# Earlier load of the RWKV LoRA weights, a reordered key-normalisation loop, and added keys computed on GpSimd

A Trainium2 kernel in raw Bass, reviewed for correctness before it was run.

## The reference

~~~python
import jax
import jax.numpy as jnp
from jax import lax
import numpy as np
D_MODEL = 1024
BATCH = 1
SEQ = 512
DEPTH = 2
HEAD_DIM = 64
N_HEADS_A = D_MODEL // HEAD_DIM // 2
N_GROUPS_B = D_MODEL // HEAD_DIM // 2
WIDTH_A = N_HEADS_A * HEAD_DIM
WIDTH_B = N_GROUPS_B * HEAD_DIM
MIX_WIDTH = WIDTH_A + WIDTH_B
MIX_IN_WIDTH = 3 * WIDTH_A + 2 * WIDTH_B
DILATED_PATTERNS = ((128, 1), (512, 4), (2048, 16))
SGU_CHUNK = 128
RWKV_HEADS = D_MODEL // HEAD_DIM
D_DECAY_LORA = 64
D_AAA_LORA = 64
D_MV_LORA = 32
D_GATE_LORA = 160
RWKV_GN_EPS = 64e-5
N_EXPERTS = 16
N_EXPERT_GROUPS = 4
EXPERTS_PER_GROUP = N_EXPERTS // N_EXPERT_GROUPS
TOP_K = 2
D_EXPERT = 256
N_EVEN = (DEPTH + 1) // 2
N_ODD = DEPTH // 2
RMS_EPS = 1e-6
kernel_name = 'hybrid_dilated_sgu_rwkv7_grouped_moe'
def _rmsnorm(x):
    xf = x.astype(jnp.float32)
    return (xf * lax.rsqrt(jnp.mean(xf * xf, axis=-1, keepdims=True) + RMS_EPS)).astype(x.dtype)
def _ada(c_act, w, b):
    shift, scale, gate = jnp.split(c_act @ w + b, 3, axis=-1)
    return shift[:, None], scale[:, None], gate[:, None]
def _from_sub(t, S, L):
    B, R = t.shape[0], t.shape[1]
    rest = t.shape[4:]
    t = t.reshape((B, R, -1) + rest)[:, :, :L]
    return jnp.swapaxes(t, 1, 2).reshape((B, L * R) + rest)[:, :S]
def _dilated_branch(q, k, v, dilation, span):
    B, S, H, Dh = q.shape
    L = -(-S // dilation)
    n_blk = -(-L // span)
    Lp = n_blk * span
    def to_sub(t):
        t = jnp.pad(t, ((0, 0), (0, L * dilation - S), (0, 0), (0, 0)))
        t = jnp.swapaxes(t.reshape(B, L, dilation, H, Dh), 1, 2)
        t = jnp.pad(t, ((0, 0), (0, 0), (0, Lp - L), (0, 0), (0, 0)))
        return t.reshape(B, dilation, n_blk, span, H, Dh)
    def with_prev(t):
        prev = jnp.pad(t, ((0, 0), (0, 0), (1, 0), (0, 0), (0, 0), (0, 0)))[:, :, :-1]
        return jnp.concatenate([prev, t], axis=3)
    qb = to_sub(q)
    kw = with_prev(to_sub(k))
    vw = with_prev(to_sub(v))
    s = jnp.einsum('brnqhd,brnkhd->brnhqk', qb, kw).astype(jnp.float32) * (Dh ** -0.5)
    q_pos = jnp.arange(span)[:, None] + span
    k_pos = jnp.arange(2 * span)[None, :]
    dist = q_pos - k_pos
    band = (dist >= 0) & (dist <= span)
    no_prev = (jnp.arange(n_blk)[:, None, None] == 0) & (k_pos[None] < span)
    valid = band[None] & ~no_prev
    s = jnp.where(valid[:, None], s, -jnp.inf)
    m = jnp.max(s, axis=-1, keepdims=True)
    p = jnp.exp(s - m)
    den = jnp.sum(p, axis=-1, keepdims=True)
    o = jnp.einsum('brnhqk,brnkhd->brnhqd', p, vw.astype(jnp.float32)) / den
    lse = (m + jnp.log(den))[..., 0]
    o = jnp.swapaxes(o, 3, 4)
    lse = jnp.swapaxes(lse, 3, 4)
    return _from_sub(o, S, L), _from_sub(lse, S, L)
def _dilated_attention(q, k, v):
    outs, lses = [], []
    for window, dilation in DILATED_PATTERNS:
        o, lse = _dilated_branch(q, k, v, dilation, window // dilation)
        outs.append(o)
        lses.append(lse)
    wts = jax.nn.softmax(jnp.stack(lses), axis=0)
    o = jnp.sum(wts[..., None] * jnp.stack(outs), axis=0)
    return o.astype(q.dtype)
def _spatial_gating(u, z, norm_g, w_s, b_s):
    B, S, _ = u.shape
    u = jax.nn.gelu(u, approximate=False)
    z = _rmsnorm(jax.nn.gelu(z, approximate=False)) * norm_g
    zc = z.reshape(B, S // SGU_CHUNK, SGU_CHUNK, N_GROUPS_B, HEAD_DIM)
    causal = jnp.tril(jnp.ones((SGU_CHUNK, SGU_CHUNK), dtype=bool))
    w = jnp.where(causal, w_s, 0)
    mixed = jnp.einsum('gij,bcjgd->bcigd', w, zc) + b_s.T[:, :, None]
    return u * mixed.reshape(B, S, WIDTH_B)
def _even_mixer(h, w_in, w_out, sgu_norm_g, sgu_w, sgu_b):
    B, S, _ = h.shape
    proj = h @ w_in
    q, k, v, u, z = jnp.split(proj, [WIDTH_A, 2 * WIDTH_A, 3 * WIDTH_A, 3 * WIDTH_A + WIDTH_B], axis=-1)
    heads = lambda t: t.reshape(B, S, N_HEADS_A, HEAD_DIM)
    o_a = _dilated_attention(heads(q), heads(k), heads(v)).reshape(B, S, WIDTH_A)
    o_b = _spatial_gating(u, z, sgu_norm_g, sgu_w, sgu_b)
    return jnp.concatenate([o_a, o_b], axis=-1) @ w_out
def _wkv7(r, w_log, k, v, a, b):
    B, T, H, N = r.shape
    f32 = jnp.float32
    decay = jnp.exp(-jnp.exp(w_log.astype(f32)))
    seq = tuple(jnp.moveaxis(t.astype(f32), 1, 0) for t in (r, decay, k, v, a, b))
    def step(state, inp):
        r_t, w_t, k_t, v_t, a_t, b_t = inp
        sa = jnp.einsum('bhvk,bhk->bhv', state, a_t)
        state = (state * w_t[:, :, None, :] + sa[..., None] * b_t[:, :, None, :]
                 + v_t[..., None] * k_t[:, :, None, :])
        return state, jnp.einsum('bhvk,bhk->bhv', state, r_t)
    _, y = lax.scan(step, jnp.zeros((B, H, N, N), f32), seq)
    return jnp.moveaxis(y, 0, 1)
def _rwkv7_time_mix(h, v_first, vres, mu, w_rkv, w_o, w0, w1, w2, a0, a1, a2,
                    g1, g2, k_k, k_a, r_k, ln_w, ln_b):
    B, T, C = h.shape
    H, N = RWKV_HEADS, HEAD_DIM
    xx = jnp.pad(h, ((0, 0), (1, 0), (0, 0)))[:, :-1] - h
    xr, xw, xk, xv, xa, xg = [h + xx * mu[i] for i in range(6)]
    r = xr @ w_rkv[0]
    k = xk @ w_rkv[1]
    v = xv @ w_rkv[2]
    w = -jax.nn.softplus(-(w0 + jnp.tanh(xw @ w1) @ w2)) - 0.5
    if vres is None:
        v_first = v
    else:
        v0, v1, v2 = vres
        v = v + (v_first - v) * jax.nn.sigmoid(v0 + (xv @ v1) @ v2)
    a = jax.nn.sigmoid(a0 + (xa @ a1) @ a2)
    g = jax.nn.sigmoid(xg @ g1) @ g2
    heads = lambda t: t.reshape(B, T, H, N)
    kk = heads(k * k_k).astype(jnp.float32)
    kk = kk / jnp.maximum(jnp.linalg.norm(kk, axis=-1, keepdims=True), 1e-12)
    k = k * (1 + (a - 1) * k_a)
    rh, kh, vh, ah = heads(r), heads(k), heads(v), heads(a).astype(jnp.float32)
    y = _wkv7(rh, heads(w), kh, vh, -kk, kk * ah)
    mean = jnp.mean(y, axis=-1, keepdims=True)
    var = jnp.mean(jnp.square(y - mean), axis=-1, keepdims=True)
    y = ((y - mean) * lax.rsqrt(var + RWKV_GN_EPS)).reshape(B, T, C).astype(h.dtype)
    y = y * ln_w + ln_b
    y = y + (jnp.sum(rh * kh * r_k, axis=-1, keepdims=True) * vh).reshape(B, T, C)
    return (y * g) @ w_o, v_first
def _moe(h, router_w, router_b, w1, w3, w2):
    B, S, D = h.shape
    t = h.reshape(-1, D)
    n_tok = t.shape[0]
    s = jax.nn.sigmoid(t.astype(jnp.float32) @ router_w.astype(jnp.float32))
    sel = (s + router_b.astype(jnp.float32)).reshape(n_tok, N_EXPERT_GROUPS, EXPERTS_PER_GROUP)
    group_score = jnp.sum(lax.top_k(sel, TOP_K)[0], axis=-1)
    g_idx = jnp.argmax(group_score, axis=-1)
    in_group = sel[jnp.arange(n_tok), g_idx]
    _, local = lax.top_k(in_group, TOP_K)
    e_idx = g_idx[:, None] * EXPERTS_PER_GROUP + local
    wts = jnp.take_along_axis(s, e_idx, axis=1)
    wts = wts / jnp.sum(wts, axis=-1, keepdims=True)
    gates = jnp.sum(jax.nn.one_hot(e_idx, N_EXPERTS, dtype=jnp.float32) * wts[..., None], axis=1)
    gates = gates.astype(t.dtype)
    y = jnp.zeros_like(t)
    for e in range(N_EXPERTS):
        hid = jax.nn.silu(t @ w1[e]) * (t @ w3[e])
        y = y + gates[:, e:e + 1] * (hid @ w2[e])
    return y.reshape(B, S, D)
def setup_inputs(seed: int = 0) -> dict:
    key = jax.random.key(seed)
    ks = iter(jax.random.split(key, 48))
    nrm = lambda shape, scale: jax.random.normal(next(ks), shape, jnp.float32) * scale
    D = D_MODEL
    inp = {}
    inp['x'] = nrm((BATCH, SEQ, D), 1.0)
    inp['c'] = nrm((BATCH, D), 1.0)
    inp['ada_w'] = nrm((DEPTH, 2, D, 3 * D), 0.5 * D ** -0.5)
    inp['ada_b'] = nrm((DEPTH, 2, 3 * D), 0.02)
    inp['mix_w_in'] = nrm((N_EVEN, D, MIX_IN_WIDTH), D ** -0.5)
    inp['mix_w_out'] = nrm((N_EVEN, MIX_WIDTH, D), MIX_WIDTH ** -0.5)
    inp['sgu_norm_g'] = 1.0 + nrm((N_EVEN, WIDTH_B), 0.05)
    inp['sgu_w'] = nrm((N_EVEN, N_GROUPS_B, SGU_CHUNK, SGU_CHUNK), SGU_CHUNK ** -0.5)
    inp['sgu_b'] = 1.0 + nrm((N_EVEN, N_GROUPS_B, SGU_CHUNK), 0.1)
    inp['rwkv_mu'] = jax.random.uniform(next(ks), (N_ODD, 6, D), jnp.float32)
    inp['rwkv_w_rkv'] = nrm((N_ODD, 3, D, D), D ** -0.5)
    inp['rwkv_w_o'] = nrm((N_ODD, D, D), D ** -0.5)
    inp['rwkv_w0'] = jax.random.uniform(next(ks), (N_ODD, D), jnp.float32, -6.5, -1.5)
    inp['rwkv_w1'] = nrm((N_ODD, D, D_DECAY_LORA), D ** -0.5)
    inp['rwkv_w2'] = nrm((N_ODD, D_DECAY_LORA, D), 0.1 * D_DECAY_LORA ** -0.5)
    inp['rwkv_a0'] = nrm((N_ODD, D), 0.1)
    inp['rwkv_a1'] = nrm((N_ODD, D, D_AAA_LORA), D ** -0.5)
    inp['rwkv_a2'] = nrm((N_ODD, D_AAA_LORA, D), D_AAA_LORA ** -0.5)
    inp['rwkv_v0'] = 1.0 + nrm((N_ODD - 1, D), 0.1)
    inp['rwkv_v1'] = nrm((N_ODD - 1, D, D_MV_LORA), D ** -0.5)
    inp['rwkv_v2'] = nrm((N_ODD - 1, D_MV_LORA, D), D_MV_LORA ** -0.5)
    inp['rwkv_g1'] = nrm((N_ODD, D, D_GATE_LORA), D ** -0.5)
    inp['rwkv_g2'] = nrm((N_ODD, D_GATE_LORA, D), D_GATE_LORA ** -0.5)
    inp['rwkv_k_k'] = 0.85 + nrm((N_ODD, D), 0.05)
    inp['rwkv_k_a'] = 1.0 + nrm((N_ODD, D), 0.05)
    inp['rwkv_r_k'] = nrm((N_ODD, RWKV_HEADS, HEAD_DIM), 0.1)
    inp['rwkv_ln_w'] = 1.0 + nrm((N_ODD, D), 0.05)
    inp['rwkv_ln_b'] = nrm((N_ODD, D), 0.02)
    inp['router_w'] = nrm((D, N_EXPERTS), D ** -0.5)
    inp['router_b'] = nrm((N_EXPERTS,), 0.01)
    inp['moe_w1'] = nrm((DEPTH, N_EXPERTS, D, D_EXPERT), D ** -0.5)
    inp['moe_w3'] = nrm((DEPTH, N_EXPERTS, D, D_EXPERT), D ** -0.5)
    inp['moe_w2'] = nrm((DEPTH, N_EXPERTS, D_EXPERT, D), D_EXPERT ** -0.5)
    inp['final_norm_g'] = 1.0 + nrm((D,), 0.05)
    return inp
def reference(x, c, ada_w, ada_b, mix_w_in, mix_w_out, sgu_norm_g, sgu_w, sgu_b,
              rwkv_mu, rwkv_w_rkv, rwkv_w_o, rwkv_w0, rwkv_w1, rwkv_w2,
              rwkv_a0, rwkv_a1, rwkv_a2, rwkv_v0, rwkv_v1, rwkv_v2,
              rwkv_g1, rwkv_g2, rwkv_k_k, rwkv_k_a, rwkv_r_k, rwkv_ln_w, rwkv_ln_b,
              router_w, router_b, moe_w1, moe_w3, moe_w2, final_norm_g):
    c_act = jax.nn.silu(c)
    v_first = None
    for layer in range(DEPTH):
        i = layer // 2
        shift, scale, gate = _ada(c_act, ada_w[layer, 0], ada_b[layer, 0])
        h = _rmsnorm(x) * (1 + scale) + shift
        if layer % 2 == 0:
            y = _even_mixer(h, mix_w_in[i], mix_w_out[i], sgu_norm_g[i], sgu_w[i], sgu_b[i])
        else:
            vres = None if i == 0 else (rwkv_v0[i - 1], rwkv_v1[i - 1], rwkv_v2[i - 1])
            y, v_first = _rwkv7_time_mix(
                h, v_first, vres, rwkv_mu[i], rwkv_w_rkv[i], rwkv_w_o[i],
                rwkv_w0[i], rwkv_w1[i], rwkv_w2[i], rwkv_a0[i], rwkv_a1[i], rwkv_a2[i],
                rwkv_g1[i], rwkv_g2[i], rwkv_k_k[i], rwkv_k_a[i], rwkv_r_k[i],
                rwkv_ln_w[i], rwkv_ln_b[i])
        x = x + gate * y
        shift, scale, gate = _ada(c_act, ada_w[layer, 1], ada_b[layer, 1])
        h = _rmsnorm(x) * (1 + scale) + shift
        x = x + gate * _moe(h, router_w, router_b, moe_w1[layer], moe_w3[layer], moe_w2[layer])
    return _rmsnorm(x) * final_norm_g
_drawn_inputs = setup_inputs
def setup_inputs(seed=0):
    import zlib
    import numpy as np
    out = dict(_drawn_inputs(seed))
    spreads = {}
    factors = {'sgu_norm_g': 3.037,
     'rwkv_w1': 8.0,
     'rwkv_w2': 8.0,
     'rwkv_a0': 5.474,
     'rwkv_ln_w': 3.183,
     'rwkv_ln_b': 8.0}
    for name, (base, spread) in spreads.items():
        noise = np.random.default_rng([zlib.crc32(name.encode()), seed]).standard_normal(out[name].shape)
        drawn = base * np.exp(spread * noise) if base else spread * noise
        out[name] = jnp.asarray(drawn.astype(out[name].dtype))
    for name, factor in factors.items():
        out[name] = (out[name] * factor).astype(out[name].dtype)
    return out
~~~

## The kernel before

This version passed the check below.

Parts that the change does not touch are left out, as marked.

~~~python
from contextlib import ExitStack
import concourse.bass as bass
from concourse import mybir
from concourse.alu_op_type import AluOpType as ALU
F32 = mybir.dt.float32
I32 = mybir.dt.int32
ACT = mybir.ActivationFunctionType
AX = mybir.AxisListType.X
P = 128
D = 1024
S = 512
NB = S // P
KC = D // P
HD = 64
NHA = 8
WA = NHA * HD
NEXP, NGRP, EPG, DEXP = 16, 4, 4, 256
NADA = 4
SPAN = 128
EPS = 1e-6
GN_EPS = 64e-5
KAPPA = float(2.718281828459045 ** -0.5)
NEG = 1e30
MAX_ITEMS = 24
RING = 6
LONG = 2
def bank_plan():
# ... lines 28 to 59 left out
    for layer in range(2):
# ... lines 61 to 74 left out
        add("gate")
    return plan
def rwkv_plan(add):
    add("wl")
# ... lines 79 to 84 left out
    for c in range(KC + 1):
        if c < KC:
            add("k1")
            add("zw")
            add("za")
        if c:
            add("nrm")
# ... lines 92 to 113 left out
LEVELS = 6
def scan_steps():
    steps = [("cumulate", 0), ("exponents", 0), ("scale", 0)]
    for c in range(KC + 2):
# ... lines 118 to 154 left out
        while norm:
            take(norm)
    return steps
FILLED_TOGETHER = {
    "xT": ("xTa", "xTv"), "mod": ("vec", "mod"), "mixer_in": ("q", "k", "v", "u", "z"),
    "attention": ("score", "pT", "oT"), "gating": ("swT", "mix", "sT"),
    "rwkv_in": ("wl", "al", "gl", "v1", "r1", "k1", "zw", "za", "nrm"),
    "triangles": ("bkT", "bon", "sc", "lo", "X", "Tn", "Tt"), "walk": ("R", "U", "Y", "dS"), "rwkv_out": ("g", "yT"),
    "route": ("logit", "rank", "list"), "y": ("y",), "gate": ("gate",), "o": ("o",)}
EMPTIED_TOGETHER = {
    "mod_dve": ("vec", "mod"), "xT_act": ("xTa",), "xT_dve": ("xTv",), "mixer_in_act": ("k", "u", "z"),
    "mixer_in_dve": ("q", "v"), "mixer_act": ("pT", "oT", "swT", "sT"), "mixer_dve": ("score", "mix"), "o_dve": ("o",),
    "rwkv_in_act": ("wl", "al", "gl", "v1", "r1", "zw", "za"), "rwkv_in_dve": ("k1", "nrm"),
    "scan_act": ("bkT", "lo", "X", "Tn", "U", "Y"), "scan_dve": ("bon", "sc", "Tt", "R", "dS"),
    "y_dve": ("g", "y"), "gate_act": ("yT", "gate", "logit"), "route_dve": ("rank", "list")}
def shared(plan, families, what, sem):
    sems, value = {}, {}
    for family, kinds in families.items():
        count = 0
        for kind, n, _ in plan:
            if kind in kinds:
                count += 1
                value[kind, n + 1] = count
                sems[kind] = sem(f"{family}_{what}")
    return sems, lambda kind, n: (sems[kind], value[kind, n])
def build(nc, io):
    ctx = ExitStack()
    with ctx:
        def sb(name, shape, dt=F32):
            return ctx.enter_context(nc.sbuf_tensor(name, shape, dt))
        sems = {}
        def sem(name):
            if name not in sems:
                sems[name] = ctx.enter_context(nc.semaphore(name))
            return sems[name]
        arena = sb("arena", [P, 8, 4096])
        def area(i, pattern=None, **kw):
            a = arena[:, i, :]
            return a.rearrange(pattern, **kw) if pattern else a
        X = area(0, "p (b f) -> p b f", b=NB)
        HT = area(1, "p (c t) -> p c t", c=KC)
        XN = area(2, "p (b f) -> p b f", b=NB)
# ... lines 197 to 201 left out
        SW = arena[:, 5, 2048:3072].rearrange("p (g j) -> p g j", g=NHA)
        SWT = arena[:, 5, 3072:4096].rearrange("p (g j) -> p g j", g=NHA)
        Pb = arena[:, 2, 0:1536].rearrange("p (n s) -> p n s", n=3)
        PT = arena[:, 2, 1536:3072].rearrange("p (n s) -> p n s", n=3)
        OB = arena[:, 2, 3072:4096].rearrange("p (n s) -> p n s", n=2)
# ... lines 207 to 209 left out
        WR = sb("WR", [P, 2, KC, 512])
        W2 = sb("W2", [P, 2, 2, D])
        LO = sb("LO", [P, 2304])
        TWA2 = sb("TWA2", [P, 2 * S])
        TWA = TWA2[:, 0:S]
        TG = sb("TG", [P, 2, S])
# ... lines 216 to 220 left out
        MA = w2flat[:, 0:512]
        MU = w2flat[:, 512:1024]
        DI = w2flat[:, 1024:1536].bitcast(I32)
        VA = LO[:, 0:P]
        VB = LO[:, P:2 * P]
        vecA = sb("vecA", [P, 104])
        vecB = sb("vecB", [P, 104])
        cact = sb("cact", [P, KC])
        MOD = sb("MOD", [P, NADA, 24])
        GB = sb("GB", [P, D])
        DG = TG[:, :, :].rearrange("p a (b c) -> p (a b) c", c=P)
# ... lines 232 to 237 left out
        rden = sb("rden", [P, 2, NHA])
        tmp = sb("tmp", [P, 2, 512])
        RWt = sb("RWt", [P, KC, NEXP])
        rb = sb("rb", [P, NEXP])
# ... lines 242 to 245 left out
        SLI = sb("SLI", [P, 2, NB], I32)
        CN = sb("CN", [1, 32], I32)
        LI = sb("LI", [P, 32], I32)
        IDX = sb("IDX", [P, 1], I32)
        bsT = vecB[:, 96:104]
        gz = sqz
        Xg = arena[:, 3, 0:1024]
# ... lines 253 to 257 left out
        CB = arena[:, 6:8, :].rearrange("p a n -> p (a n)").rearrange("p (k f) -> p k f", k=8)
        xn_dram = nc.dram_tensor("xn_rows", (S, D), F32, kind="Internal").ap()
        y_dram = nc.dram_tensor("expert_rows", (MAX_ITEMS * P, D), F32, kind="Internal").ap()
        PS = ctx.enter_context(nc.psum_tensor("PS", [P, 8, 512], F32))
        SG = LO[:, 0:64]
        CH = LO[:, 832:896].rearrange("p (b e) -> p b e", b=NB)
        HOTI = LO[:, 896:1096].rearrange("p (k i) -> p k i", k=8)
        HOTR = LO[:, 1280:2304].rearrange("p (k r) -> p k r", k=8)
        SLF = sb("SLF", [P, 8])
        RI = sb("RI", [P, 2, 8], I32)
        RF = sb("RF", [P, 2, 8])
        def masks(v, link):
            ts, stt = nc.vector.tensor_scalar, nc.vector.scalar_tensor_tensor
            low = tmp[:, 0, :].bitcast(I32)
            v.wait_ge(sem("dist"), 1)
            link(ts(low, DI[:, :], 3, None, ALU.bitwise_and))
# ... lines 274 to 279 left out
        def route(v, link, layer, M):
            tt, ts, stt, red = (nc.vector.tensor_tensor, nc.vector.tensor_scalar, nc.vector.scalar_tensor_tensor,
                                nc.vector.tensor_reduce)
            G = NB * NGRP
            sel = LO[:, 64:128]
            A, B = LO[:, 128:384], LO[:, 384:640]
            rank, m1, m2 = LO[:, 640:704], LO[:, 704:768], LO[:, 768:832]
            at = [1096]
            def small(n):
                at[0] += n
                return LO[:, at[0] - n:at[0]]
            v1, v2, gs, grank, gsel = (small(G) for _ in range(5))
            s1, s2, su = (small(NB) for _ in range(3))
# ... lines 293 to 369 left out
        XX = area(2, "p (c t) -> p c t", c=KC)
        XM = [area(3, "p (c t) -> p c t", c=KC), area(4, "p (c t) -> p c t", c=KC)]
        V1 = area(5, "p (b f) -> p b f", b=NB)
        R1 = area(6, "p (c t) -> p c t", c=KC)
        K1 = area(7, "p (c t) -> p c t", c=KC)
        SGW, AA, KK = XM[0], XM[1], XX
        AR = HT
        RN = [GB[:, 0:512], GB[:, 512:1024]]
        W1L = LO[:, 0:512].rearrange("p (c f) -> p c f", c=KC)
        A1L = LO[:, 512:1024].rearrange("p (c f) -> p c f", c=KC)
        G1L = LO[:, 1024:2304].rearrange("p (c f) -> p c f", c=KC)
        WA2 = w2flat[:, 0:1024]
        G2A = w2flat[:, 1024:2048]
        G2B = w2flat[0:32, 2048:3072]
        LNW = w2flat[:, 0:1024]
        LNB = TWA2[:, :]
        MK = w2flat[:, 3072:3584].bitcast(I32)
        t1 = arena[:, 1, :].rearrange("p (n j t) -> p n j t", n=8, j=NB)
        Tn = [t1[:, h] for h in range(2)]
        XT = [t1[:, 2 + h] for h in range(2)]
        Tt = [[t1[:, 4 + 2 * par + h] for h in range(2)] for par in range(2)]
        LT = [GB[:, h * 512:h * 512 + 512].rearrange("p (j t) -> p j t", j=NB) for h in range(2)]
        LM = [LO[:, h * 512:h * 512 + 512].rearrange("p (j t) -> p j t", j=NB) for h in range(2)]
        CU = LO[:, 1024:1536]
        E1 = LO[:, 1536:2048]
        wrf = WR[:, :, :, :].rearrange("p a b c -> p (a b c)")
        PM = [[wrf[:, (2 * par + h) * 1536:(2 * par + h + 1) * 1536].rearrange("p (j m t) -> p j m t", j=NB, m=3)
               for h in range(2)] for par in range(2)]
        BK = [wrf[:, 6144 + par * 1024:6144 + (par + 1) * 1024].rearrange("p (j m f) -> p j m f", j=NB, m=2)
              for par in range(2)]
        LV = sb("LV", [P, P])
        pairs = tmp[:, 1, 256:384]
        joins = tmp[:, 1, 384:512]
        NM = w2flat[:, 3584:4096]
        MID = sb("MID", [P, NB])
        EM = sb("EM", [P, NB])
        EE = sb("EE", [P, NB])
        DD = sb("DD", [P, 3, NB])
        BON = tmp[:, 1, 192:256].rearrange("p (c n) -> p c n", c=KC)
        RH = LO[:, 2048:2176].rearrange("p (h d) -> p h d", h=2)
        UU = LO[:, 2176:2304].rearrange("p (h d) -> p h d", h=2)
        ST = tmp[:, 1, 0:128].rearrange("p (h d) -> p h d", h=2)
        SD = tmp[:, 1, 128:192]
        oka = sb("oka", [P, KC])
        sm = sb("sm", [P, 4, 8])
        plan = bank_plan()
# ... lines 416 to 425 left out
        def bank(kind, n):
            return PS[:, drained_at[kind, n][0], :]
        def open_bank(pe, kind, n):
            b, before = drained_at[kind, n]
            if before:
                pe.wait_ge(*free(before[0], before[1] + 1))
            return PS[:, b, :]
        block = ctx.enter_context(nc.Block())
        tiles = [(io["mix_w_in"][0], n * 512) for n in range(5)] + [(io["mix_w_out"][0], n * 512) for n in range(2)]
# ... lines 435 to 444 left out
        def moe_sem(layer, name):
            return sem(f"m{layer}_{name}")
        @block.sync
        def _(sp):
# ... lines 449 to 487 left out
            for m in range(2 * KC):
                ada(1, m)
                if m % 4 == 3 and m < 12:
                    tile(2 + m // 4)
            tile(5)
            tile(6)
            for L in (2, 3):
                for m in range(2 * KC):
                    ada(L, m)
            def moe(layer):
                M = lambda name: moe_sem(layer, name)
                sp.wait_ge(sem("xn"), NB * (2 * layer + 2))
                sp.dma_start(xn_dram.rearrange("(b p) f -> p b f", p=P), XN).then_inc(M("rows_out"), 16)
                sp.wait_ge(*full("y", 8 * (layer + 1)))
                sp.wait_ge(M("items"), 1)
                n = sp.value_load(CN[0:1, 0:1], min_val=8, max_val=MAX_ITEMS)
                def load(i, e, slot):
                    w = lambda name: io[name][layer][bass.ds(e, 1)]
                    sp.dma_start(WR[:, slot, :, 0:DEXP], w("moe_w1").rearrange("e (c p) f -> p (e c) f", p=P)
                                 ).then_inc(M("w1_in"), 16)
                    sp.dma_start(WR[:, slot, :, DEXP:2 * DEXP], w("moe_w3").rearrange("e (c p) f -> p (e c) f", p=P)
                                 ).then_inc(M("w3_in"), 16)
                    sp.dma_start(W2[:, slot, :, :], w("moe_w2").rearrange("e (c p) f -> p (e c) f", p=P)
                                 ).then_inc(M("w2_in"), 16)
                def earlier(count):
                    sp.wait_ge(M("w1_in"), count)
                    sp.wait_ge(M("w3_in"), count)
                    sp.wait_ge(M("w2_in"), count)
                for i in range(2):
                    e = sp.value_load(CN[0:1, i + 1:i + 2], min_val=0, max_val=NEXP - 1)
                    if i:
                        earlier(i * 16)
                    load(i, e, i)
                used, loaded = sp.alloc_register(f"used{layer}"), sp.alloc_register(f"loaded{layer}")
                sp.reg_mov(used, 1)
                sp.reg_mov(loaded, 32)
                with sp.Fori(2, n) as i:
                    e = sp.value_load(CN[0:1, bass.ds(i + 1, 1)], min_val=0, max_val=NEXP - 1)
                    sp.wait_ge(M("items"), 1)
                    sp.wait_ge(M("up"), used)
                    sp.wait_ge(M("down"), used)
                    earlier(loaded)
                    w = lambda name: io[name][layer][bass.ds(e, 1)]
                    slot = bass.ds(i % 2, 1)
                    sp.dma_start(WR[:, slot, :, 0:DEXP].rearrange("p s c f -> p (s c) f"),
                                 w("moe_w1").rearrange("e (c p) f -> p (e c) f", p=P)).then_inc(M("w1_in"), 16)
                    sp.dma_start(WR[:, slot, :, DEXP:2 * DEXP].rearrange("p s c f -> p (s c) f"),
                                 w("moe_w3").rearrange("e (c p) f -> p (e c) f", p=P)).then_inc(M("w3_in"), 16)
                    sp.dma_start(W2[:, slot, :, :].rearrange("p s c f -> p (s c) f"),
                                 w("moe_w2").rearrange("e (c p) f -> p (e c) f", p=P)).then_inc(M("w2_in"), 16)
                    sp.reg_add(used, used, 1)
                    sp.reg_add(loaded, loaded, 16)
            moe(0)
            n = sp.value_load(CN[0:1, 0:1], min_val=8, max_val=MAX_ITEMS)
            sp.wait_ge(moe_sem(0, "items"), 1)
            sp.wait_ge(moe_sem(0, "down"), n)
            for k in range(3):
                sp.wait_ge(moe_sem(0, f"w{k + 1}_in"), n * 16)
            sp.dma_start(W1L, io["rwkv_w1"][0].rearrange("(c p) f -> p c f", p=P)).then_inc(sem("lora_in"), 16)
            sp.dma_start(A1L, io["rwkv_a1"][0].rearrange("(c p) f -> p c f", p=P)).then_inc(sem("lora_in"), 16)
            sp.dma_start(G1L, io["rwkv_g1"][0].rearrange("(c p) f -> p c f", p=P)).then_inc(sem("lora_in"), 16)
            sp.wait_ge(moe_sem(0, f"pair_in{NB - 1}"), 32)
            tile(7)
            tile(8)
            sp.dma_start(WA2[0:HD, :], io["rwkv_w2"][0]).then_inc(sem("wa2_in"), 16)
            sp.dma_start(WA2[HD:P, :], io["rwkv_a2"][0]).then_inc(sem("wa2_in"), 16)
            sp.dma_start(G2A, io["rwkv_g2"][0, 0:P, :]).then_inc(sem("g2_in"), 16)
            sp.dma_start(G2B, io["rwkv_g2"][0, P:P + 32, :]).then_inc(sem("g2_in"), 16)
            for n in range(9, 13):
                tile(n)
            sp.wait_ge(*full("za", KC))
            sp.dma_start(LNW, io["rwkv_ln_w"][0].partition_broadcast(P)).then_inc(sem("ln_in"), 16)
            sp.dma_start(LNB, io["rwkv_ln_b"][0].partition_broadcast(P)).then_inc(sem("ln_in"), 16)
            sp.wait_ge(*full("Y", 8 * KC))
            tile(13)
            tile(14)
            moe(1)
            sp.wait_ge(sem("x_done"), 32)
            sp.dma_start(LNW, io["final_norm_g"].partition_broadcast(P)).then_inc(sem("fin_in"), 16)
            for b in range(NB):
                sp.wait_ge(sem("fin"), b + 1)
                sp.dma_start(io["out"][0, b * P:(b + 1) * P, :], XN[:, b, :]).then_inc(sem("out_done"), 16)
            sp.wait_ge(sem("out_done"), 16 * NB)
        @block.gpsimd
        def _(gp):
            done = [0]
            def link(ins):
                done[0] += 1
                ins.then_inc(sem("pool_chain"), 1)
                gp.wait_ge(sem("pool_chain"), done[0])
            link(gp.memset(ident[:, :], 0.0))
            gp.affine_select(out=ident[:, :], in_=ident[:, :], compare_op=ALU.not_equal, fill=1.0, base=0,
                             pattern=[[-1, P]], channel_multiplier=1).then_inc(sem("ident_ready"), 1)
            gp.memset(ones[:, :], 1.0).then_inc(sem("ones_ready"), 1)
# ... lines 582 to 616 left out
            def moe(layer):
                M = lambda name: moe_sem(layer, name)
# ... lines 619 to 632 left out
                    gp.wait_ge(M("xg_in"), i * 16 + 16)
                    gp.tensor_copy(IDX[:, :], LI[:, bass.ds(i + 1, 1)]).then_inc(M("idx"), 1)
                    gp.wait_ge(M("rows_out"), 16)
                    gp.wait_ge(M("idx"), indexed)
                    gp.wait_ge(M("tx"), turned)
                    gp.reg_add(indexed, indexed, 1)
                    gp.reg_add(turned, turned, 1)
                    gp.reg_add(gathered, gathered, 16)
                    gp.indirect_dma_start(Xg, None, xn_dram, src).then_inc(M("xg_in"), 16)
                gp.wait_ge(M("row_out"), n * 16 + 16)
                gp.reg_add(gathered, gathered, 16)
                gp.wait_ge(M("rows_out"), 16)
                gp.wait_ge(M("xg_in"), gathered)
                for b in range(NB):
                    for j in range(2):
                        gp.indirect_dma_start(CB[:, 2 * b + j, :], None, y_dram,
                                              bass.IndirectOffsetOnAxis(ap=SLI[:, j, b:b + 1], axis=0)
                                              ).then_inc(M(f"pair_in{b}"), 16)
            moe(0)
            rms(3, ms[:, :], rstd[:, :], None, NB)
            link(gp.memset(blk[:, :], 0.0))
            link(gp.memset(blk[0:HD, 0:HD], 1.0))
            gp.memset(blk[HD:P, HD:P], 1.0).then_inc(sem("blk_ready"), 1)
            gp.wait_ge(sem("blk_ready"), 1)
            link(gp.memset(NM[:, :], 1.0))
            gp.memset(NM[:, 0:S:P], 0.0).then_inc(sem("blk_ready"), 1)
            gp.wait_ge(sem("levels"), 1)
            link(gp.tensor_scalar(pairs[:, :], LV[:, :], 1.0, None, ALU.is_equal))
            gp.wait_ge(*full("k1", 8))
            gp.wait_ge(sem("knorm"), KC)
            gp.memset(wrf[:, 0:6144], 0.0).then_inc(sem("zeroed"), 1)
            gp.wait_ge(sem("kk_unit"), KC)
            gp.memset(GB[:, :], 0.0).then_inc(sem("zeroed"), 1)
            for step in scan_steps():
                if step[0] == "lower":
                    _, c, h = step
                    gp.wait_ge(sem("lt_ready"), NB * (2 * c + h + 1))
                    if c >= 2:
                        gp.wait_ge(*full("U", 8 * (c - 1)))
                    pairs4 = pairs[:, :].unsqueeze(1).to_broadcast([P, NB, P])
                    idb = ident[:, :].unsqueeze(1).to_broadcast([P, NB, P])
                    link(gp.tensor_tensor(Tt[c % 2][h], LT[h], pairs4, ALU.mult))
                    gp.tensor_tensor(Tt[c % 2][h], Tt[c % 2][h], idb, ALU.add).then_inc(sem("tt0"), 1)
                    level(gp, c, h, 0)
                elif step[0] == "T" and step[3] < LEVELS - 2:
                    level(gp, step[1], step[2], step[3] + 1)
                elif step[0] == "rstd":
                    c = step[1]
                    gp.wait_ge(sem("gn_var"), c + 1)
                    gp.tensor_tensor(sm[:, 3, :], sm[:, 2, :], mhalf[:, 0:8], ALU.pow).then_inc(sem("gn_rstd"), 1)
                elif step[0] == "output":
                    c = step[1]
                    y3 = SGW[:, c, :].rearrange("p (j f) -> p j f", j=NB)
                    if c == 0:
                        gp.wait_ge(sem("ln_in"), 32)
                    bc = lambda a: a[:, c * P:(c + 1) * P].unsqueeze(1).to_broadcast([P, NB, P])
                    gp.wait_ge(sem("gn_y"), c + 1)
                    link(gp.tensor_tensor(y3, y3, bc(LNW), ALU.mult))
                    link(gp.tensor_tensor(y3, y3, bc(LNB), ALU.add))
                    v3 = V1[:, :, c * P:(c + 1) * P]
                    gp.wait_ge(sem("gn_bv"), c + 1)
                    gp.tensor_tensor(v3, v3, y3, ALU.add).then_inc(sem("y_ready"), 1)
            moe(1)
            rms(5, ms[:, :], rstd[:, :], None, NB)
        @block.scalar
        def _(act):
            def squares(n):
# ... lines 700 to 766 left out
            def moe(layer):
                M = lambda name: moe_sem(layer, name)
                L = 2 * layer + 1
# ... lines 770 to 795 left out
            def rwkv():
# ... lines 797 to 811 left out
                for c in range(KC):
                    act.wait_ge(*full("zw", c + 1))
                    nc.scalar.activation(SGW[:, c, :], bank("zw", c), ACT.Sigmoid, bias=vecB[:, 48 + c:49 + c]
                                         ).then_inc(drained["zw"], 1)
                    act.wait_ge(*full("za", c + 1))
                    if c == 0:
                        act.wait_ge(sem("mixed"), 48)
                    nc.scalar.activation(AR[:, c, :], bank("za", c), ACT.Sigmoid, bias=vecB[:, 56 + c:57 + c]
                                         ).then_inc(drained["za"], 1)
                    act.wait_ge(sem("kkr"), c + 1)
                    if c >= 2:
                        act.wait_ge(*full("nrm", c - 1))
                    sq = (CU, E1)[c % 2]
                    nc.scalar.activation(sq, KK[:, c, :], ACT.Square).then_inc(sem("ksq"), 1)
                    if c:
                        norm(c - 1)
                norm(KC - 1)
                n_sc = {k: 0 for k in ("X", "N", "U", "Y")}
                for step in scan_steps():
# ... lines 831 to 886 left out
                    elif kind == "square":
                        c = step[1]
                        act.wait_ge(sem("gn_mean"), c + 1)
                        nc.scalar.activation(KK[:, c, :], SGW[:, c, :], ACT.Square).then_inc(sem("gn_sq"), 1)
                for c in range(KC):
                    copy(HT[:, c, :], "yT", c, bank("yT", c))
# ... lines 893 to 897 left out
        def _(v):
# ... lines 899 to 949 left out
            def residual(layer):
                v.wait_ge(*free("gate", 2 * (2 * layer + 1)))
                for n in range(8):
# ... lines 953 to 955 left out
                    cols = slice(half * 512, half * 512 + 512)
                    tt(tmp[:, n % 2, :], bank("y", k), GB[:, cols], ALU.mult).then_inc(drained["y"], 1)
                    v.wait_ge(*free("y", k + 1))
                    tt(X[:, b, cols], X[:, b, cols], tmp[:, n % 2, :], ALU.add).then_inc(sem("x_done"), 1)
            for k, (dst, _) in enumerate(((vecA, VA), (vecB, VB))):
                v.wait_ge(*full("vec", k + 1))
                nc.vector.tensor_copy(dst[:, :], bank("vec", k)[:, 0:104]).then_inc(drained["vec"], 1)
# ... lines 963 to 1041 left out
            def moe(layer):
                M = lambda name: moe_sem(layer, name)
                L = 2 * layer + 1
# ... lines 1045 to 1082 left out
            def rwkv():
                rms(3, sem("ss_ready"), 12, D)
                normed(2)
                hT(2, 2)
                low = tmp[:, :, :].rearrange("p a b -> p (a b)").bitcast(I32)
                xr, sh = low[:, 0:P], low[:, P:2 * P]
                link(nc.vector.tensor_copy(sh, io128[:, :]))
                link(ts(xr, ones[:, :], tid[:, 0:1], None, ALU.mult))
                link(tt(xr, xr, sh, ALU.bitwise_xor))
                link(ts(LV[:, :], xr, 0.0, None, ALU.is_gt))
                for lv in range(1, LEVELS + 1):
                    link(stt(LV[:, :], xr, float(2 ** lv), LV[:, :], ALU.is_ge, ALU.add))
                link(tt(LV[:, :], LV[:, :], upper[:, :], ALU.mult))
                for k in range(4):
                    if k % 2:
                        tt(MK[:, k * P:(k + 1) * P], upper[:, :], ident[:, :], ALU.add)
                    else:
                        nc.vector.tensor_copy(MK[:, k * P:(k + 1) * P], upper[:, :])
                ts(oka[:, :], vecB[:, 72:80], -1.0, 1.0, ALU.mult, ALU.add).then_inc(sem("levels"), 1)
                v.wait_ge(*free("xTa", 12))
                v.wait_ge(*free("xTv", 12))
                v.wait_ge(*full("xTa", 12))
                for c in range(KC):
                    tt(XX[:, c, 1:S], HT[:, c, 0:S - 1], HT[:, c, 1:S], ALU.subtract)
                    last = ts(XX[:, c, 0:1], HT[:, c, 0:1], -1.0, None, ALU.mult)
                link(last)
                used = {2: ("wl", 1), 3: ("al", 1), 4: ("gl", 2), 5: ("v1", 8)}
                for m, mu in enumerate((1, 4, 5, 3, 0, 2)):
                    if m in used:
                        k, n = used[m]
                        v.wait_ge(*full(k, n))
                    for c in range(KC):
                        stt(XM[m % 2][:, c, :], XX[:, c, :], vecB[:, mu * 8 + c:mu * 8 + c + 1], HT[:, c, :],
                            ALU.mult, ALU.add).then_inc(sem("mixed"), 1)
                for c in range(KC + 2):
                    if c < KC:
                        v.wait_ge(*full("k1", c + 1))
                        nc.vector.tensor_copy(K1[:, c, :], bank("k1", c)).then_inc(drained["k1"], 1)
                        v.wait_ge(*free("k1", c + 1))
                        ts(KK[:, c, :], K1[:, c, :], vecB[:, 64 + c:65 + c], None, ALU.mult).then_inc(sem("kkr"), 1)
                    if 1 <= c <= KC:
                        m = c - 1
                        if m >= 2:
                            v.wait_ge(sem("kk_unit"), m - 1)
                        v.wait_ge(*full("nrm", m + 1))
                        ts(RN[m % 2], bank("nrm", m), 1e-24, None, ALU.max).then_inc(drained["nrm"], 1)
                    if c >= 2:
                        m = c - 2
                        v.wait_ge(sem("knorm"), m + 1)
                        v.wait_ge(sem("ksq"), m + 1)
                        link(nc.vector.reciprocal(RN[m % 2], RN[m % 2]))
                        tt(KK[:, m, :], KK[:, m, :], RN[m % 2], ALU.mult).then_inc(sem("kk_unit"), 1)
                        v.wait_ge(*free("za", m + 1))
                        link(ts(tmp[:, 0, :], AR[:, m, :], vecB[:, 72 + m:73 + m], oka[:, m:m + 1],
                                ALU.mult, ALU.add))
                        link(tt(K1[:, m, :], K1[:, m, :], tmp[:, 0, :], ALU.mult))
                v.wait_ge(sem("kk_unit"), KC)
                def added_key(c):
                    return tt(AA[:, c, :], AR[:, c, :], KK[:, c, :], ALU.mult)
                link(added_key(0))
                num = {k: 0 for k in ("sc", "Tn", "Tt", "R", "dS")}
                def nxt(kind):
                    num[kind] += 1
                    return num[kind] - 1
                b4 = lambda a: a.rearrange("p (j t) -> p j t", j=NB)
                for step in scan_steps():
                    kind = step[0]
                    if kind == "cumulate":
                        c = step[1]
                        if c:
                            v.wait_ge(*full("bon", c))
                        else:
                            v.wait_ge(*free("zw", KC))
                        stt(tmp[:, 0, :], R1[:, c, :], vecB[:, 80 + c:81 + c], K1[:, c, :], ALU.mult, ALU.mult
                            ).then_inc(sem("rk"), 1)
                        if c:
                            v.wait_ge(sem("prep_done"), c)
                        link(nc.vector.tensor_tensor_scan(CU, NM[:, :], SGW[:, c, :], 0.0, ALU.mult, ALU.add))
                        link(nc.vector.tensor_copy(MID[:, :], CU[:, HD - 1:S:P]))
                        tt(b4(CU), b4(CU), MID[:, :].unsqueeze(2).to_broadcast([P, NB, P]), ALU.subtract
                           ).then_inc(sem("cc"), 1)
                        v.wait_ge(sem("cc"), c + 1)
                        tt(SGW[:, c, :], CU, SGW[:, c, :], ALU.subtract).then_inc(sem("ce"), 1)
                        if c == 0:
                            for m in range(1, KC):
                                last = added_key(m)
                            link(last)
                    elif kind == "scale":
                        c = step[1]
                        v.wait_ge(sem("ee"), c + 1)
                        v.wait_ge(sem("e1"), c + 1)
                        link(tt(DD[:, c % 3, 0:NB - 1], EE[:, 0:NB - 1], EM[:, 1:NB], ALU.mult))
                        tt(R1[:, c, :], R1[:, c, :], E1, ALU.mult)
                        v.wait_ge(sem("e2"), c + 1)
                        stt(KK[:, c, :], KK[:, c, :], -1.0, SGW[:, c, :], ALU.mult, ALU.mult)
                        v.wait_ge(sem("e3"), c + 1)
                        tt(AA[:, c, :], AA[:, c, :], CU, ALU.mult)
                        tt(K1[:, c, :], K1[:, c, :], CU, ALU.mult).then_inc(sem("prep_done"), 1)
                    elif kind == "turn":
                        c = step[1]
                        v.wait_ge(*full("bon", c + 1))
                        nc.vector.tensor_copy(BON[:, c, :], bank("bon", c)[:, 0:8]).then_inc(drained["bon"], 1)
                        v.wait_ge(*free("bon", c + 1))
                    elif kind == "scores":
                        _, c, h, j = step
                        n = nxt("sc")
                        v.wait_ge(*full("sc", n + 1))
                        if n == 0:
                            v.wait_ge(sem("zeroed"), 2)
                        if c >= 1:
                            v.wait_ge(*full("X", 2 * LEVELS * c))
                            v.wait_ge(sem("lm_ready"), 2 * (LEVELS - 1) * c)
                        ps = bank("sc", n)
                        nc.vector.copy_predicated(LT[h][:, j, :], MK[:, 0:P], ps[:, 0:P]).then_inc(sem("lt_ready"), 1)
                        if c >= 2:
                            v.wait_ge(*full("Y", 8 * (c - 1)))
                        nc.vector.copy_predicated(PM[c % 2][h][:, j, :, :].rearrange("p m t -> p (m t)"),
                                                  MK[:, P:4 * P], ps[:, P:4 * P]).then_inc(drained["sc"], 1)
                    elif kind == "T":
                        _, c, h, lv = step
                        n = nxt("Tt")
                        v.wait_ge(*full("Tt", n + 1))
                        if lv == 0:
# ... lines 1206 to 1251 left out
                    elif kind == "variance":
                        c = step[1]
                        v.wait_ge(sem("gn_sq"), c + 1)
                        link(red(sm[:, 0, :], KK[:, c, :].rearrange("p (n d) -> p n d", d=HD), AX, ALU.add))
                        ts(sm[:, 2, :], sm[:, 0, :], 1.0 / HD, GN_EPS, ALU.mult, ALU.add).then_inc(sem("gn_var"), 1)
                    elif kind == "output":
# ... lines 1258 to 1280 left out
        def _(pe):
# ... lines 1282 to 1406 left out
            def moe(layer):
                M = lambda name: moe_sem(layer, name)
                L = 2 * layer + 1
# ... lines 1410 to 1473 left out
            def rwkv():
                pe.wait_ge(moe_sem(0, "yt_last"), 1)
                norm_T(2)
                pe.wait_ge(sem("lora_in"), 48)
                def small(kind, k, out, w, x, m):
                    for c in range(KC):
# ... lines 1480 to 1482 left out
                    last.then_inc(filled[kind], 1)
                small("wl", 0, open_bank(pe, "wl", 0)[0:HD, :], W1L, XM[0], 0)
                small("al", 0, open_bank(pe, "al", 0)[HD:P, :], A1L, XM[1], 1)
                small("gl", 0, open_bank(pe, "gl", 0), G1L[:, :, 0:P], XM[0], 2)
                small("gl", 1, open_bank(pe, "gl", 1)[0:32, :], G1L[:, :, P:P + 32], XM[0], 2)
                pe.wait_ge(sem("mixed"), 32)
                for k in range(8):
# ... lines 1490 to 1502 left out
                for c in range(KC + 1):
                    if c < KC:
# ... lines 1505 to 1507 left out
                        mm(open_bank(pe, "zw", c), WA2[0:HD, c * P:(c + 1) * P], TWA[0:HD, :], start=True, stop=True
                           ).then_inc(filled["zw"], 1)
                        mm(open_bank(pe, "za", c), WA2[HD:P, c * P:(c + 1) * P], TWA[HD:P, :], start=True, stop=True
                           ).then_inc(filled["za"], 1)
                    if c:
                        out = open_bank(pe, "nrm", c - 1)
# ... lines 1514 to 1516 left out
                def nxt(kind):
                    num[kind] += 1
                    return num[kind] - 1
                for step in scan_steps():
                    kind = step[0]
                    if kind == "turn":
                        c = step[1]
                        pe.wait_ge(sem("prep_done"), c + 1)
                        for g in range(2):
                            out = open_bank(pe, "bkT", 2 * c + g)
                            for q in range(4):
                                j, x = 2 * g + q // 2, (AA, K1)[q % 2]
                                last = nc.tensor.transpose(out[:, q * P:(q + 1) * P], x[:, c, j * P:(j + 1) * P],
                                                           ident[:, :])
# ... lines 1531 to 1533 left out
                        for j in range(NB):
                            last = mm(out[:, 2 * j:2 * j + 2], tmp[:, 0, j * P:(j + 1) * P], blk[:, 0:P:HD],
                                      start=True, stop=True)
                        last.then_inc(filled["bon"], 1)
# ... lines 1538 to 1597 left out
                    elif kind in ("R", "U", "Y", "dS"):
# ... lines 1599 to 1602 left out
                        V = V1[:, j, head]
# ... lines 1604 to 1607 left out
                        if kind == "R":
# ... lines 1609 to 1613 left out
                            if j:
                                last = mm(out[:, 0:HD], KK[lo, c, at], st, start=False, stop=True)
                            last.then_inc(filled["R"], 1)
                        elif kind == "U":
# ... lines 1618 to 1651 left out
            moe(1)
    return nc
_INS = ['x', 'c', 'ada_w', 'ada_b', 'mix_w_in', 'mix_w_out', 'sgu_norm_g', 'sgu_w', 'sgu_b',
        'rwkv_mu', 'rwkv_w_rkv', 'rwkv_w_o', 'rwkv_w0', 'rwkv_w1', 'rwkv_w2', 'rwkv_a0', 'rwkv_a1', 'rwkv_a2',
        'rwkv_g1', 'rwkv_g2', 'rwkv_k_k', 'rwkv_k_a', 'rwkv_r_k', 'rwkv_ln_w', 'rwkv_ln_b',
        'router_w', 'router_b', 'moe_w1', 'moe_w3', 'moe_w2', 'final_norm_g']
def kernel(**inputs):
# ... lines 1659 to 1663 left out
    for name in _INS:
        a = np.ascontiguousarray(inputs[name])
        arrays[f"in_{name}"] = a
        io[name] = nc.dram_tensor(f"in_{name}", a.shape, mybir.dt.from_np(a.dtype), kind="ExternalInput").ap()
    io["out"] = nc.dram_tensor("out", (1, S, D), F32, kind="ExternalOutput").ap()
    build(nc, io)
    r = run_bass_kernel_spmd(nc, [arrays], core_ids=[0])
    return r.results[0]["out"]
~~~

## The change

The change fills idle time around the first expert layer and the start of the RWKV scan. The three LoRA matrices are fetched into `LO` once the routing lists exist, so that the load overlaps the expert loop. The key-normalisation loop does the `K1` scaling while the ScalarE square root is pending, which shortens the loop by one trip. Seven of the eight `AA = AR * KK` products move from VectorE to GpSimd, handed over through a counter named `added_key`.

~~~diff
--- before.py
+++ after.py
@@ -517,8 +517,12 @@
                     e = sp.value_load(CN[0:1, i + 1:i + 2], min_val=0, max_val=NEXP - 1)
                     if i:
                         earlier(i * 16)
                     load(i, e, i)
+                if layer == 0:
+                    sp.dma_start(W1L, io["rwkv_w1"][0].rearrange("(c p) f -> p c f", p=P)).then_inc(sem("lora_in"), 16)
+                    sp.dma_start(A1L, io["rwkv_a1"][0].rearrange("(c p) f -> p c f", p=P)).then_inc(sem("lora_in"), 16)
+                    sp.dma_start(G1L, io["rwkv_g1"][0].rearrange("(c p) f -> p c f", p=P)).then_inc(sem("lora_in"), 16)
                 used, loaded = sp.alloc_register(f"used{layer}"), sp.alloc_register(f"loaded{layer}")
                 sp.reg_mov(used, 1)
                 sp.reg_mov(loaded, 32)
                 with sp.Fori(2, n) as i:
@@ -542,11 +546,8 @@
             sp.wait_ge(moe_sem(0, "items"), 1)
             sp.wait_ge(moe_sem(0, "down"), n)
             for k in range(3):
                 sp.wait_ge(moe_sem(0, f"w{k + 1}_in"), n * 16)
-            sp.dma_start(W1L, io["rwkv_w1"][0].rearrange("(c p) f -> p c f", p=P)).then_inc(sem("lora_in"), 16)
-            sp.dma_start(A1L, io["rwkv_a1"][0].rearrange("(c p) f -> p c f", p=P)).then_inc(sem("lora_in"), 16)
-            sp.dma_start(G1L, io["rwkv_g1"][0].rearrange("(c p) f -> p c f", p=P)).then_inc(sem("lora_in"), 16)
             sp.wait_ge(moe_sem(0, f"pair_in{NB - 1}"), 32)
             tile(7)
             tile(8)
             sp.dma_start(WA2[0:HD, :], io["rwkv_w2"][0]).then_inc(sem("wa2_in"), 16)
@@ -662,8 +663,12 @@
             gp.wait_ge(sem("knorm"), KC)
             gp.memset(wrf[:, 0:6144], 0.0).then_inc(sem("zeroed"), 1)
             gp.wait_ge(sem("kk_unit"), KC)
             gp.memset(GB[:, :], 0.0).then_inc(sem("zeroed"), 1)
+            gp.wait_ge(sem("added_key"), 1)
+            for c in range(1, KC):
+                gp.tensor_tensor(AA[:, c, :], AR[:, c, :], KK[:, c, :], ALU.mult).then_inc(sem("added_key"), 1)
+            gp.wait_ge(sem("added_key"), KC)
             for step in scan_steps():
                 if step[0] == "lower":
                     _, c, h = step
                     gp.wait_ge(sem("lt_ready"), NB * (2 * c + h + 1))
@@ -1113,34 +1118,30 @@
                         v.wait_ge(*full(k, n))
                     for c in range(KC):
                         stt(XM[m % 2][:, c, :], XX[:, c, :], vecB[:, mu * 8 + c:mu * 8 + c + 1], HT[:, c, :],
                             ALU.mult, ALU.add).then_inc(sem("mixed"), 1)
-                for c in range(KC + 2):
+                for c in range(KC + 1):
                     if c < KC:
                         v.wait_ge(*full("k1", c + 1))
                         nc.vector.tensor_copy(K1[:, c, :], bank("k1", c)).then_inc(drained["k1"], 1)
                         v.wait_ge(*free("k1", c + 1))
                         ts(KK[:, c, :], K1[:, c, :], vecB[:, 64 + c:65 + c], None, ALU.mult).then_inc(sem("kkr"), 1)
-                    if 1 <= c <= KC:
+                    if c:
                         m = c - 1
                         if m >= 2:
                             v.wait_ge(sem("kk_unit"), m - 1)
                         v.wait_ge(*full("nrm", m + 1))
                         ts(RN[m % 2], bank("nrm", m), 1e-24, None, ALU.max).then_inc(drained["nrm"], 1)
-                    if c >= 2:
-                        m = c - 2
+                        v.wait_ge(*free("za", m + 1))
+                        link(ts(tmp[:, 0, :], AR[:, m, :], vecB[:, 72 + m:73 + m], oka[:, m:m + 1],
+                                ALU.mult, ALU.add))
+                        link(tt(K1[:, m, :], K1[:, m, :], tmp[:, 0, :], ALU.mult))
                         v.wait_ge(sem("knorm"), m + 1)
                         v.wait_ge(sem("ksq"), m + 1)
                         link(nc.vector.reciprocal(RN[m % 2], RN[m % 2]))
                         tt(KK[:, m, :], KK[:, m, :], RN[m % 2], ALU.mult).then_inc(sem("kk_unit"), 1)
-                        v.wait_ge(*free("za", m + 1))
-                        link(ts(tmp[:, 0, :], AR[:, m, :], vecB[:, 72 + m:73 + m], oka[:, m:m + 1],
-                                ALU.mult, ALU.add))
-                        link(tt(K1[:, m, :], K1[:, m, :], tmp[:, 0, :], ALU.mult))
                 v.wait_ge(sem("kk_unit"), KC)
-                def added_key(c):
-                    return tt(AA[:, c, :], AR[:, c, :], KK[:, c, :], ALU.mult)
-                link(added_key(0))
+                tt(AA[:, 0, :], AR[:, 0, :], KK[:, 0, :], ALU.mult).then_inc(sem("added_key"), 1)
                 num = {k: 0 for k in ("sc", "Tn", "Tt", "R", "dS")}
                 def nxt(kind):
                     num[kind] += 1
                     return num[kind] - 1
@@ -1162,14 +1163,11 @@
                         tt(b4(CU), b4(CU), MID[:, :].unsqueeze(2).to_broadcast([P, NB, P]), ALU.subtract
                            ).then_inc(sem("cc"), 1)
                         v.wait_ge(sem("cc"), c + 1)
                         tt(SGW[:, c, :], CU, SGW[:, c, :], ALU.subtract).then_inc(sem("ce"), 1)
-                        if c == 0:
-                            for m in range(1, KC):
-                                last = added_key(m)
-                            link(last)
                     elif kind == "scale":
                         c = step[1]
+                        v.wait_ge(sem("added_key"), c + 1)
                         v.wait_ge(sem("ee"), c + 1)
                         v.wait_ge(sem("e1"), c + 1)
                         link(tt(DD[:, c % 3, 0:NB - 1], EE[:, 0:NB - 1], EM[:, 1:NB], ALU.mult))
                         tt(R1[:, c, :], R1[:, c, :], E1, ALU.mult)
~~~

## The check

The check is the build for the chip, then a run in the instruction-level simulator with its race detector on. The run must end, and the outputs must be finite and agree with the reference within bounds. The ways it can end:

A. it passes
B. a data race: two accesses to the same memory (SBUF, PSUM or DRAM) that nothing orders, a PSUM bank conflict among them
C. a semaphore race: a wait that different increments can meet, or an increment or clear that is not ordered with a wait and can change what the wait sees
D. deadlock or hang: instructions wait on each other for ever, whether the build finds the cycle, the simulator stops, or the run times out
E. NaN or inf turns up in an output or on the way
F. wrong values: finite, but they differ from the reference by more than the check allows
G. a read of memory that was never written or still holds another tile's data, or an access out of bounds
H. the build refuses the kernel: no space, an operand or instruction that the hardware rules do not allow, or a check of the builder such as low-precision accumulation
I. the chip stops the program with an error

## The review, before the run

**LoRA load into `LO`.** This place deserves the least trust. `W1L`, `A1L` and `G1L` cover `LO` columns 0:2304, which is all of it. The routing scratch lives there too: `SG`, `sel`, `A`, `B`, `rank`, `m1`, `m2`, `CH`, `HOTI`, `HOTR` and the `small` columns.

The old DMAs waited for `down >= n`. The new ones follow `sp.wait_ge(M("items"), 1)` and the first two expert loads.
- ScalarE's `SG` write and PE's `HOTI`/`HOTR` reads feed VectorE, which makes the lists, so `items` should order them.
- Combine-time reads of `LO` are excluded: the old load did not wait for `pair_in` and would already have raced with them.
- Two things remain unshown. One is a VectorE read of `s1`, `s2` or `su` after the `items` increment. The other is an expert-loop buffer placed in `LO`.
- `Xg` and `CB` are in the arena, and `SLI`, `LI`, `CN`, `SLF`, `RI` and `RF` have their own tensors. That suggests `LO` is dead after `items`.

`lora_in` still gets 3 × 16, and PE waits for 48. No intermediate value is waited on.

**Normalisation loop, progress.** In trip c, VectorE publishes `kkr` c+1, drains `nrm` c-1, then waits for `knorm` c.
- ScalarE gives that count in its trip c through `norm(c - 1)`. It needs `zw` c, `za` c and `kkr` c+1, and `nrm` c-2 when c >= 2.
- PE issues `zw` c and `za` c before `nrm` c-1, and `nrm` c-1 needs only `ksq` c. There is no cycle.
- At c = 8 the final `norm(KC - 1)` supplies `knorm` 8.
- The shared VectorE drain counter still goes k1 c, then nrm c-1, which is plan order.

**Normalisation loop, data.**
- `RN[m % 2]` is refilled only after `kk_unit` m-1, so the multiply for chunk m-2 has finished with it.
- `KK[m]` is overwritten after `ksq` m+1, so ScalarE's square has read it.
- `K1[m]` was drained and waited on in the trip before. Its product and the `tmp[:, 0, :]` write are both linked.
- `AR[m]` is covered by `v.wait_ge(*free("za", m + 1))`.

**`added_key` counts.** VectorE adds one for `AA[0]`. GpSimd waits for that one before its seven increments, so the total is 8 and increments from different engines are ordered. VectorE's `scale` c waits for c+1: value 1 is its own, and value c+1 is GpSimd's product for chunk c. GpSimd issues all seven products before the scan and needs nothing from `scale`, so there is no deadlock.

**GpSimd inputs.**
- `kk_unit >= KC` covers every `KK` write. VectorE now waits for `za` before each `kk_unit`, so `AR` is covered too.
- `AA` is `XM[1]`. GpSimd has already waited for `full("k1", 8)`, the last PE reader.
- VectorE rewrites `KK[c]` and `AA[c]` only after the new wait in `scale`.

**Reuse of `AR`.** `AR` is `HT`, area 1, and `t1` overlays it: `Tn` on chunks 0–1, `XT` on 2–3, `Tt` on 4–7. The Trainium skill's "GPSIMD Engine Reference" says consecutive Pool instructions are no barrier between its cores. Here `gp.wait_ge(sem("added_key"), KC)` closes the products before any `lower` step.
- GpSimd's `Tt` writes come after that wait.
- `XT` and later triangle writes depend on `LM` or `tt0` from GpSimd's `lower`.
- The first `Tn` fill should be a transpose of `Tt` behind `tt0`. That code is not shown, but the initial triangle needs the `pairs` mask and identity that only GpSimd applies.

**Removed links.** In chunk 0's `cumulate` step the old `link(last)` protected chunks 1 to 7 of `AA`, and `scale` now waits instead. Other chunks never had that link after `ce`. `AA[0]` is read again only after `added_key` 1.

**Numerics and legality.** The products are the same fp32 multiplies, in SBUF, starting at partition 0. GpSimd touches no PSUM, and no operand shape changes.

Chances: A 76, B 15, C 2, D 2, E 1, F 2, G 1, H 1, I 0.

Forecast: A.

## The result

The version passed the check.

## An earlier try

An earlier version of this change failed with a data race:

~~~text
RaceCondition: Single-core race (core 0)
WRITE(arena) without proper synchronization with prior op READ(arena) which is Pool instruction #102, but this WRITE is only synchronized with Pool instructions through #98.
Prior Instruction I-634 :  PL TensorTensor out=[dt.float32@arena_set+18432:[[32768, 128], [1, 512]]] in=[dt.float32@arena_set+6144:[[32768, 128], [1, 512]], dt.float32@arena_set+10240:[[32768, 128], [1, 512]]] op=AluOpType.mult  update:S[added_key]++1
Current Instruction I-639 :  PL TensorTensor wait:S[lt_ready]>=4 out=[dt.float32@arena_set+6144:[[32768, 128], [1, 512]]] in=[dt.float32@GB_set:[[1024, 128], [1, 512]], dt.float32@tmp_set+768:[[1024, 128], [0, 4], [1, 128]]] op=AluOpType.mult  update:S[pool_chain]++1
~~~

From that version to this one:

~~~diff
--- before.py
+++ after.py
@@ -661,18 +661,19 @@
             link(gp.tensor_scalar(pairs[:, :], LV[:, :], 1.0, None, ALU.is_equal))
             gp.wait_ge(*full("k1", 8))
             gp.wait_ge(sem("knorm"), KC)
             gp.memset(wrf[:, 0:6144], 0.0).then_inc(sem("zeroed"), 1)
             gp.wait_ge(sem("kk_unit"), KC)
             gp.memset(GB[:, :], 0.0).then_inc(sem("zeroed"), 1)
             gp.wait_ge(sem("added_key"), 1)
             for c in range(1, KC):
                 gp.tensor_tensor(AA[:, c, :], AR[:, c, :], KK[:, c, :], ALU.mult).then_inc(sem("added_key"), 1)
+            gp.wait_ge(sem("added_key"), KC)
             for step in scan_steps():
                 if step[0] == "lower":
                     _, c, h = step
                     gp.wait_ge(sem("lt_ready"), NB * (2 * c + h + 1))
                     if c >= 2:
                         gp.wait_ge(*full("U", 8 * (c - 1)))
                     pairs4 = pairs[:, :].unsqueeze(1).to_broadcast([P, NB, P])
                     idb = ident[:, :].unsqueeze(1).to_broadcast([P, NB, P])
                     link(gp.tensor_tensor(Tt[c % 2][h], LT[h], pairs4, ALU.mult))
~~~

## Which parts matter

Each of these was run through the same check:

- the change without its part at lines 521 to 521 (from `used, loaded = sp.alloc_register(f"used{layer}"), sp.alloc_register(f"`) of the kernel before: deadlocked ("DeadlockException: Deadlock detected! / simulate(): machine quiescent with 29 timeline(s) still parked — deadlock: /   core 0 I-10530: parked on DeviceAcquire { device: Engine { engine: Activation, component: WAIT_STAGE }, role: OTHER, parts: DeviceParts { mask: 65535, mode: 0 } }")
- the change without its part at lines 546 to 548 (from `sp.dma_start(W1L, io["rwkv_w1"][0].rearrange("(c p) f -> p c f", p=P))`) of the kernel before: failed with a data race ("RaceCondition: Single-core race (core 0) / READ(LO) without proper synchronization with prior op WRITE(LO) that updates lora_in to 64, but this READ only waited on lora_in >= 48. The prior op is SDMA packets on HWDGE queue of SP (qSPDynamicHW) engines 0,1,2,3,4,5,6,7,8,9,10,11,12,13,14,15 (#141 on engine 0). / Prior Instruction I-330 :  SP DMACopy wait:S[m0_w3_in]>=R[SP_tmp_325] out=[dt.float32@LO_set:[[2304, 128], [64, 8], [1, 64]]] in=[dt.float32@in_rwkv_w1_set:[[64, 128], [8192, 8], [1, 64]]] queue=qSPDynamicHW mode=Copy oob_is_err=True cce_op=AluOpTy")

## Why

**The Pool products and the `Tt` writes.** This is a place the runs settle. `AR = HT` is area 1, and `t1` lies over the same area, so `Tt[0][0]` is `t1[:, 4]`, the same bytes as `AR` chunk 4. Area 1 starts at element 4096, and 4096 + 4 × 512 = 6144, the address in the earlier try's report. The prior instruction reads 6144 and 10240 and writes 18432. These are chunk 4 of `AR`, `KK` and `AA`, so it is trip c = 4 of the new loop.

In that try the first `lower` step waited only for `lt_ready` >= 4, which VectorE raises. VectorE's score step waits for `zeroed` 2, and that covers GpSimd only as far as the memset of `GB`. Trip c = 4 is Pool #102, so trip c = 1 is #99. The stated limit of #98 then fits that memset. Nothing covered the products that followed.

The line `gp.wait_ge(sem("added_key"), KC)` closes this. `added_key` reaches 8 only after all seven GpSimd products, and the `Tt` write comes after the wait. The diff between the two versions is that one line.

**`added_key` as a handover.** VectorE makes the first increment, after `kk_unit` has reached `KC`. GpSimd waits for 1 and then adds seven. Values 2 to 8 therefore belong to chunks 1 to 7 in order.

In `scale`, `v.wait_ge(sem("added_key"), c + 1)` stands before VectorE rewrites `KK[c]` and `AA[c]`. For chunk 0 it also replaces the removed `link(added_key(0))`. For c of 1 or more, waiting for `c` instead would no longer cover GpSimd's product for chunk c, so the rewrite of `KK[c]` and `AA[c]` would need some other ordering; not run. GpSimd finishes its loop without needing anything from the scan, so no cycle forms.

**The early load into `LO`.** `W1L`, `A1L` and `G1L` fill `LO` columns 0:2304, where the routing scratch also lives. On SP the new copies come after `sp.wait_ge(M("items"), 1)`. The race detector raised nothing, so in this run the routing accesses to `LO` were ordered with those copies. The routing code that would show how is partly left out.

In this kernel the total of `lora_in` is 48. Three copies of 16 share one semaphore, and PE waits for the full sum.
- With the old loads kept as well, the total becomes 96. The run reported a read that waited for 48 against the copy that takes `lora_in` to 64.
- With the new loads left out, no copy raises `lora_in`. In code order PE's `pe.wait_ge(sem("lora_in"), 48)` comes after `norm_T(2)` in `rwkv()`. Nothing raises that semaphore, so the wait is never met, and the machine stops. The message names a parked Activation instruction, which the text does not tie to a line.

The guard `if layer == 0:` keeps that total at 48, because `moe` is called twice. A version without it was not run.

**The shorter normalisation loop.** VectorE now waits for `knorm` c in trip c, after raising `kkr` c + 1 and draining `nrm` c - 1. ScalarE needs that `kkr` before its square and `norm(c - 1)`, so the raise must precede the wait, and it does. Putting the reciprocal block ahead of the `kkr` increment would make ScalarE and VectorE wait for each other; not run.

`RN[m % 2]` is refilled only after `v.wait_ge(sem("kk_unit"), m - 1)`, when the multiply for chunk m - 2 has finished with it. `KK[m]` is rewritten only after `ksq` m + 1, so the square has read it.

**Values.** The products are the same multiplies on fp32 tiles, moved to another engine, and the outputs stayed within bounds.

**Not settled.** No run removes the `scale` wait or the loop reordering alone, so those arguments rest on the code and on the pass.

## On a chip

The pass does not show whether the moves save time: by the Trainium skill's "GPSIMD Engine Reference" a two-input elementwise op is about twice as slow on GpSimd as on VectorE, and the two engines can contend for a shared SBUF interface. Whether a chip would have gone wrong without the last `added_key` wait is also open, because that page measures stale reads of partitions another core wrote, while here the report is a write after a read over the same partitions.

## The review in hindsight

The forecast was right. The deciding step was "Here `gp.wait_ge(sem("added_key"), KC)` closes the products before any `lower` step", reached by laying `t1` over `AR` chunk by chunk. The earlier try failed exactly where that line is missing, at chunk 4 against `Tt[0][0]`.

One support was loose. The review leaned on the rule that consecutive Pool instructions are no barrier between cores, whose measured case is reading partitions that another core wrote. Here a write follows a read over the same 128 partitions, element for element. The detector's demand for a wait is what the run shows.

The early load was ranked as the least trusted place, with two gaps stated plainly. The pass shows no fault from either. The count "`lora_in` still gets 3 × 16, and PE waits for 48" was also the right one to make: both runs with a part left out failed on that count.

## What to carry to other kernels

When work moves to another engine, look at what that engine does next: its own later writes may land on the bytes the moved work reads, and a wait on another engine's semaphore proves no more about the moved work than that other engine had waited for, directly or through others. Overlay every alias of the moved operands by address before trusting program order. When a load moves earlier, recount its semaphore: one copy too many can make a full-sum wait ambiguous, and one too few leaves it waiting for ever.
